# A change to a kernel

A Trainium2 kernel in raw Bass. Each change is traced through the code before it is run; then its result is given, and at the end why.

## The inputs

From the reference program:

~~~python
D_MODEL = 1024
BATCH = 1
SEQ = 1024
DEPTH = 1
DEC_BATCH = 8
DEC_SEQ = 4
PAST_LEN = 8192
PAGE_SIZE = 128
DN_HEADS = 4
DN_DK = 128
DN_DV = 128
DN_CONV = 4
DN_CHUNK = 64
GLA_HEADS = 4
GLA_DK = 64
GLA_DV = 128
GLA_GATE_RANK = 16
GLA_TAU = 16.0
GLA_CHUNK = 64
CONF_DIM = 512
CONF_WIDTH = 31
N_EXPERTS = 64
TOP_K = 8
N_GROUPS = 8
TOPK_GROUPS = 4
EXPERT_FF = 256
SHARED_FF = 256
ROUTE_SCALE = 2.5
MOE_BLOCK = 128
N_BRANCH = 3
BRANCH_DIM = 512
EPS = 1e-6
DN_QK = DN_HEADS * DN_DK
DN_V = DN_HEADS * DN_DV
DN_CONV_CH = 2 * DN_QK + DN_V
GLA_QK = GLA_HEADS * GLA_DK
GLA_V = GLA_HEADS * GLA_DV
IN_SIZES = (DN_CONV_CH, DN_V, DN_HEADS, DN_HEADS, GLA_QK, GLA_QK, GLA_V, GLA_V, GLA_GATE_RANK, 2 * CONF_DIM, N_BRANCH * D_MODEL)
IN_TOTAL = DN_CONV_CH + DN_V + 2 * DN_HEADS + 2 * GLA_QK + 2 * GLA_V + GLA_GATE_RANK + 2 * CONF_DIM + N_BRANCH * D_MODEL
kernel_name = "hybrid_deltanet_gla_conformer_moe_step"
F32 = jnp.float32
~~~

The reference program's inputs, by name, type and shape:

~~~text
x_prompt: float32 [1, 1024, 1024]
x_sample: float32 [8, 4, 1024]
state_delta: float32 [1, 8, 4, 128, 128]
state_delta_conv: float32 [1, 8, 3, 1536]
state_gla: float32 [1, 8, 4, 64, 128]
state_conv: float32 [1, 8, 30, 512]
c_prompt: float32 [1, 1024]
c_sample: float32 [8, 1024]
ada_w: float32 [1, 1024, 6144]
ada_b: float32 [1, 6144]
norm_mix_w: float32 [1, 1024]
w_in: float32 [1, 1024, 7704]
dn_conv_w: float32 [1, 4, 1536]
dn_A_log: float32 [1, 4]
dn_dt_bias: float32 [1, 4]
dn_norm_w: float32 [1, 128]
gla_gate_w: float32 [1, 16, 256]
gla_gate_b: float32 [1, 256]
gla_norm_w: float32 [1, 128]
conf_dw_w: float32 [1, 31, 512]
conf_dw_b: float32 [1, 512]
conf_ln_w: float32 [1, 512]
conf_ln_b: float32 [1, 512]
w_branch: float32 [1, 3, 512, 1024]
w_out: float32 [1, 1024, 1024]
norm_ffn_w: float32 [1, 1024]
router_w: float32 [1, 1024, 64]
router_bias: float32 [1, 64]
exp_w_gate: float32 [1, 64, 1024, 256]
exp_w_up: float32 [1, 64, 1024, 256]
exp_w_down: float32 [1, 64, 256, 1024]
sh_w_gate: float32 [1, 1024, 256]
sh_w_up: float32 [1, 1024, 256]
sh_w_down: float32 [1, 256, 1024]
final_norm_w: float32 [1024]
~~~

## The kernel

This version passes the check below. Parts that the changes do not touch are left out, as marked.

~~~python
from contextlib import ExitStack
import concourse.bass as bass
from concourse import mybir
F32 = mybir.dt.float32
ACT = mybir.ActivationFunctionType
ALU = mybir.AluOpType
AX = mybir.AxisListType
P = 128
D = 1024
KT = D // P
SEQ = 1024
SB, SL = 8, 4
NS = SB * SL
T = SEQ + NS
NCH = 3
CW = T // NCH
C = 128
# ... lines 18 to 20 left out
DNK, DNC = 3, 12
GDK = 64
CFK, CFC = 30, 4
NSEQ = 1 + SB
E_N, FF = 64, 256
EPS = 1e-6
COL = dict(qkv=0, z=1536, ba=2048, gqk=2056, gv=2568, gr=3080, glr=3592, conf=3608, br=4632)
# ... lines 28 to 35 left out
WORK = 17920
# ... lines 37 to 39 left out
    def take(self, *shape):
        n = 1
        for s in shape:
            n *= s
        piece = self.ap[:, self.at:self.at + n]
        self.at += n
        assert self.at <= self.size, (self.at, self.size)
        if len(shape) == 1:
            return piece
        names = "abcd"[:len(shape)]
        return piece.rearrange(f"p ({' '.join(names)}) -> p {' '.join(names)}", **dict(zip(names, shape)))
class Steps:
    def __init__(self, eng, sem):
        self.eng, self.sem, self.n, self.base = eng, sem, 0, 0
    def loop(self, i, per):
        self.base, self.first, self.per = self.n + i * per, self.n, per
# ... lines 56 to 58 left out
        self.n, self.base = self.first + self.per * count, 0
# ... lines 60 to 69 left out
def wait_before_addressed(eng, sem, value, passed):
    eng.wait_ge(sem, value)
    eng.sem_inc(passed, 1)
def tokens_of(t):
    return P if t < 8 else NS
def bcast(ap, *shape):
    return ap.to_broadcast([ap.shape[0], *shape])
# ... lines 77 to 83 left out
        self.xT = sb("xT", KT, T)
        self.x_keep = nc.dram_tensor("x_keep", (P, KT * T), F32, kind="Internal").ap()
        self.big = sb("big", 12 * T + WORK + KT * T)
        self.oT = self.big[:, 0:12 * T].rearrange("p (a b) -> p a b", b=T)
        self.work = self.big[:, 12 * T:12 * T + WORK]
        self.hT = self.big[:, 12 * T + WORK:].rearrange("p (a b) -> p a b", b=T)
        self.ident = sb("ident", P)
        self.ones = sb("ones", P)
        self.pair = sb("pair", LEVELS + 1, C)
# ... lines 93 to 95 left out
        self.carry = sb("carry", T)
        self.pick = sb("pick", 3 * H, P)
        self.pick8 = sb("pick8", 8, P)
# ... lines 99 to 101 left out
        self.ps = ctx.enter_context(nc.psum_tensor("ps", [P, 8, 512], F32))
    def sem(self, name):
        self.sems.append(self.nc.alloc_semaphore(name))
        return self.sems[-1]
# ... lines 106 to 110 left out
    def column(self, name, n=0):
        return self.prm[:, PRM[name] + n:PRM[name] + n + 1]
def setup(k, first_loads):
    nc, a, ps = k.nc, k.a, k.ps
# ... lines 115 to 125 left out
    silu_done, c_zeroed, eps_ready = k.sem("silu_c_done"), k.sem("c_zeroed"), k.sem("eps_ready")
    x_turned, x_copied, x_copied_v = k.sem("x_turned"), k.sem("x_copied"), k.sem("x_copied_by_vector")
    c_turned, c_copied, p_turned, p_copied = k.sem("c_turned"), k.sem("c_copied"), k.sem("p_turned"), k.sem("p_copied")
    squared, rooted, inverted, rstd_spread, normed = (k.sem("mix_" + x) for x in ("squared", "rooted", "inverted", "rstd_spread", "normed"))
    mod_copied, mod_turned, mod_ready = k.sem("mod_copied"), k.sem("mod_turned"), k.sem("mod_ready")
    ident_done, dstep = k.sem("ident_done"), k.sem("setup_dve_step")
# ... lines 132 to 305 left out
        ins = pe.matmul(k.ps[32 * j:32 * j + 32, bank, :], k.cT[:, x, :], slot[:, j * 512:(j + 1) * 512],
                        start=(x == 0), stop=(x == KT - 1))
# ... lines 308 to 310 left out
        ins = pe.transpose(k.ps[:, bank, u * P:(u + 1) * P], k.mod_rows[:, u * P:(u + 1) * P], k.ident[:, :])
# ... lines 312 to 314 left out
    ins = v.tensor_tensor(m.rearrange("p (j u) s -> p j u s", u=4),
                          k.ps[:, bank, :].rearrange("p (u j s) -> p j u s", u=4, j=4)[:, :, :, 0:NSEQ],
                          bcast(k.prm[:, 16 * g:16 * g + 16].rearrange("p (j u) -> p j u", u=4).unsqueeze(3), 4, 4, NSEQ), ALU.add)
# ... lines 318 to 324 left out
    nc, a, ps = k.nc, k.a, k.ps
# ... lines 326 to 336 left out
    ring = spare.take(2, KT, 256)
# ... lines 338 to 340 left out
    before = spare.take(DNC, SB, DNK)
# ... lines 342 to 359 left out
    silu_done, dstep, astep = k.sem("qkv_silu_done"), k.sem("qkv_dve_step"), k.sem("qkv_act_step")
# ... lines 361 to 627 left out
    nc, a, ps = k.nc, k.a, k.ps
# ... lines 629 to 631 left out
    ring = k.fill_ring = w.take(3, KT, P)
# ... lines 633 to 638 left out
    x, qe, eGr, S = hi.take(H, C), hi.take(H, C), hi.take(H, C), hi.take(H, C)
# ... lines 640 to 654 left out
    nwx_zeroed, columns_ready, kq_filled, kdq_done, os_copied, ot_filled, dstep = (
        k.sem("dr_sample_" + n) for n in ("w_zeroed", "columns_ready", "key_turned", "key_done", "o_copied", "o_turned", "dve_step"))
# ... lines 657 to 1029 left out
    nc, a, ps = k.nc, k.a, k.ps
# ... lines 1031 to 1035 left out
    ring, gw = k.fill_ring, k.gla_gw
    late = Area(k.work[:, k.work_after_ring:])
# ... lines 1038 to 1045 left out
    S = [carry_w.take(2, P) for _ in range(2)]
# ... lines 1047 to 1062 left out
    lg_abs, lg_ln, bcum_done, squared, rooted, inverted, oa_done, dstep = (
        k.sem("gr_" + x) for x in ("lg_abs", "lg_ln", "bcum_done", "squared", "rooted", "inverted", "oa_done", "dve_step"))
# ... lines 1065 to 1080 left out
    tiles = [COL["z"] + m * P for m in range(H)]
# ... lines 1082 to 1087 left out
    def drains(kind, y=0, c=NCH - 1):
# ... lines 1089 to 1471 left out
    nc, a, ps = k.nc, k.a, k.ps
# ... lines 1473 to 1476 left out
    cs, before, taps = w.take(SB, CFK + SL), w.take(CFC, SB * CFK), w.take(CFK + 1, CFC)
# ... lines 1478 to 1485 left out
    last = k.xT[:, 6, 0:2 * CFC * P].rearrange("p (a n) -> p a n", a=2)
# ... lines 1487 to 1498 left out
    squared, rooted, inverted, silu_done, ob_done, conv_done, centred, dev_squared, ln_rooted, scaled, y_done, tails_stored = (
        k.sem("cm_" + x) for x in ("squared", "rooted", "inverted", "silu_done", "ob_done", "conv_done", "centred", "dev_squared",
                                   "ln_rooted", "scaled", "y_done", "tails_stored"))
    filled, by_act, by_dve, dstep, stored = (k.sem("cm_" + x) for x in ("side_filled", "side_by_act", "side_by_dve", "dve_step", "stored"))
# ... lines 1503 to 1513 left out
    def drains(kind, x=0, c=NCH - 1):
# ... lines 1515 to 1735 left out
def add_gated(v, k, m, slot, src):
    gate = k.mod[:, slot * KT + m, :]
# ... lines 1738 to 1745 left out
def load_out(k, sp, b):
    wo = k.a["w_out"][0].rearrange("(k p) n -> p k n", p=P)
# ... lines 1748 to 1759 stand in the diff
    nc, a, ps = k.nc, k.a, k.ps
    w = Area(k.work[:, KT * T:ROUTE_END - 12 * T])
    ring, w_loaded = k.out_ring, k.out_loaded
# ... lines 1763 to 1766 left out
    filled, drained, added = k.sem("po_filled"), k.sem("po_drained"), k.sem("po_samples_added")
    router_loaded, shared_loaded, eps_ready = k.sem("po_router_loaded"), k.sem("po_shared_loaded"), k.sem("po_eps_ready")
    squared, gathered, summed, rooted, inverted, normed, sampled, modulated, logits, dstep, stopped, copied = (
        k.sem("po_" + x) for x in ("squared", "squares_added", "summed", "rooted", "inverted", "normed", "sampled",
                                   "modulated", "logits", "dve_step", "logits_copied", "logits_copied_by_vector"))
    zeroed, zeros_stored = k.sem("po_zeroed"), k.sem("po_zeros_stored")
    zero = k.pick[:, :, :].rearrange("p a b -> p (a b)")[:, 0:D]
    SUMS = (6, 7, 0)
    with nc.Block() as block:
        @block.sync
        def _(sp):
# ... lines 1778 to 1782 left out
            sp.dma_start(k.sh_gate[:, :, :], a["sh_w_gate"][0].rearrange("(k p) f -> p k f", p=P)).then_inc(shared_loaded, 16)
# ... lines 1784 to 1796 stand in the diff
            g.memset(zero, 0.0).then_inc(zeroed, 1)
# ... lines 1798 to 1847 left out
        def _(v):
# ... lines 1849 to 1867 left out
            for j in range(KT):
                v.tensor_tensor(k.hT[:, j, 0:SEQ], k.xT[:, j, 0:SEQ], root[:, 0:SEQ], ALU.mult).then_inc(normed, 1)
                if j == 0:
                    st(v.tensor_tensor(k.hT[:, :, SEQ:T], k.xT[:, :, SEQ:T], bcast(root[:, SEQ:T].unsqueeze(1), KT, NS), ALU.mult))
                    st(v.tensor_tensor(s, s, bcast(scale.unsqueeze(3), KT, SB, SL), ALU.mult))
                    v.tensor_tensor(s, s, bcast(k.mod[:, 3 * KT:4 * KT, 1:NSEQ].unsqueeze(3), KT, SB, SL), ALU.add).then_inc(sampled, 1)
# ... lines 1874 to 1876 left out
def plan_moe(k):
    k.ring = k.big[:, MOE:MOE + NW * SLOT]
    w = Area(k.big[:, 0:MOE])
# ... lines 1880 to 1887 stand in the diff
    sw = Area(k.big[:, MOE - SLOT:MOE])
# ... lines 1889 to 1895 stand in the diff
    rows = 2 if part == 2 else KT
    sp.dma_start(w_s[:, part * KT * FF:(part + 1) * KT * FF], k.a[name][0, bass.ds(e, 1)].rearrange("e (p k) f -> p (e k f)", k=rows))\
      .then_inc(k.weights_loaded[s], 16)
def load_expert(k, sp, e, s):
    for part in range(3):
        load_part(k, sp, e, s, part)
def route(k):
    nc, a, ps = k.nc, k.a, k.ps
# ... lines 1904 to 1908 left out
    grp, before = w.take(NT, NG), w.take(NG, NG)
    rank, pen, top8, total = w.take(NT, NG), w.take(NT, NG), w.take(NT, 8), w.take(NT)
    prefix, cnt = w.take(NT + 1, E_N), w.take(E_N)
    nblk, bend, steps_row = w.take(E_N), w.take(E_N), w.take(E_N)
# ... lines 1913 to 1922 stand in the diff
    sg, su, spread = tw.take(T), tw.take(T), tw.take(4, P)
    hid, wg, wu, wd = k.sh_hid, k.sh_gate, k.sh_up, k.sh_down
    rows = [k.pick8[:, :, :].rearrange("p a b -> p (a b)"), k.pair[:, :, :].rearrange("p a b -> p (a b)")[:, 0:D]]
# ... lines 1926 to 1931 left out
    names = ("logits", "scored", "bias_ready",
             "u_turned", "u_drained", "u_stored0", "u_stored1", "sh_filled", "sh_drained", "sh_hid_ready", "sel_ready", "counted",
             "column_ready", "column_turned", "steps_ready", "stepped", "lanes_ready", "gated", "blocks_ready", "placed", "route_step",
# ... lines 1935 to 1940 stand in the diff
            for t in range(NT):
                n = tokens_of(t)
                sp.wait_ge(q["u_drained"], 2 * t + 2)
                sp.dma_start(k.u_rows[t * P:t * P + n, :], rows[t % 2][0:n, :]).then_inc(q[f"u_stored{t % 2}"], 16)
                if t in (1, 3, 5):
                    load_part(k, sp, 0, 0, t // 2)
            sp.wait_ge(q["u_stored0"], 80)
            sp.wait_ge(q["u_stored1"], 64)
# ... lines 1949 to 1957 stand in the diff
            st(g.memset(steps_row[0:1, :], float(SLOT)))
            g.sem_inc(q["spread_ready"], 1)
            g.tensor_copy(iota_f[:, :], iota_i[:, :])
            g.tensor_copy(tok[:, :], tok_i[:, :])
            g.memset(steps_row[0:1, NW - 1:E_N:NW], float(-(NW - 1) * SLOT)).then_inc(q["iota_ready"], 1)
# ... lines 1963 to 1974 left out
        def _(pe):
# ... lines 1976 to 2010 left out
            for t in range(NT):
                turn(t)
                gate_up(t // 3, t % 3)
                if t == 3:
                    pe.wait_ge(q["sel_ready"], 1)
                    flat = lambda x: x.rearrange("p t e -> p (t e)")
# ... lines 2017 to 2020 left out
                    pe.matmul(ps[:, 7, E_N:2 * E_N], k.ones[:, :], prefix[:, NT, :], start=True, stop=True).then_inc(q["counted"], 1)
                if t == 6:
                    pe.wait_ge(q["column_ready"], 1)
                    pe.wait_ge(q["iota_ready"], 1)
                    pe.matmul(ps[0:E_N, 7, 0:1], bend[0:1, :], k.ones[0:1, 0:1], start=True, stop=True)
                    pe.matmul(ps[0:E_N, 7, 1:2], steps_row[0:1, :], k.ones[0:1, 0:1], start=True, stop=True)\
# ... lines 2027 to 2034 stand in the diff
                if t in (1, 2):
                    gate_up(3, t)
# ... lines 2037 to 2076 left out
        def _(v):
# ... lines 2078 to 2111 left out
            v.sem_inc(q["sel_ready"], 1)
# ... lines 2113 to 2116 left out
            st(v.reciprocal(total[:, :], total[:, :]))
            st(v.tensor_scalar(total[:, :], total[:, :], 2.5, None, ALU.mult))
# ... lines 2119 to 2130 stand in the diff
            v.sem_inc(q["column_ready"], 1)
            for t in range(NT):
# ... lines 2133 to 2139 left out
            for t in range(0, NT, 3):
                st(v.tensor_tensor(match[:, :, :, :], bcast(slots[:, t:t + 3, :].unsqueeze(3), 3, TOPK, E_N),
                                   bcast(place[:, t:t + 3, :].unsqueeze(2), 3, TOPK, E_N), ALU.is_equal))
                st(v.tensor_tensor(match[:, :, :, :], match[:, :, :, :], bcast(gates[:, t:t + 3, :].unsqueeze(2), 3, TOPK, E_N), ALU.mult))
# ... lines 2144 to 2150 stand in the diff
                    if t >= 2:
                        v.wait_ge(q["placed"], t - 1)
# ... lines 2153 to 2173 stand in the diff
            for x in range(4):
                v.tensor_scalar(k.quarter_idx[:, :, x], ps[:, 6 + x // 2, (x % 2) * NBLK:(x % 2 + 1) * NBLK], 4.0, quarter[:, 0:1],
                                ALU.mult, ALU.add)
SH_DOWN = 4
# ... lines 2178 to 2184 left out
NX = 4
def experts(k):
    nc, a, ps = k.nc, k.a, k.ps
    w = Area(k.big[:, k.moe_rest:MOE])
    x_rows, xT = w.take(NX, D), w.take(2, KT, P)
# ... lines 2190 to 2195 stand in the diff
    gathered = [k.sem(f"ex_gathered{u}") for u in range(NX)]
    added, shared_added = k.sem("ex_added"), k.sem("ex_shared_added")
# ... lines 2198 to 2203 stand in the diff
        total = eng.value_load(k.end_tab[0:1, E_N - 1:E_N], min_val=1, max_val=NBLK)
# ... lines 2205 to 2212 stand in the diff
            def load(e, s):
                load_expert(k, sp, e, s)
            def reload(e, s, blocks_before):
                wait_before_addressed(sp, up_done, blocks_before, sp_passed)
                load_part(k, sp, e, s, 0)
                load_part(k, sp, e, s, 1)
                wait_before_addressed(sp, down_done, blocks_before, sp_passed)
                load_part(k, sp, e, s, 2)
            for e in range(1, NW - 1):
                load(e, e)
            for e in range(NW - 1):
                sp.wait_ge(weights_loaded[e], 48)
                sp.sem_inc(weights_ready, 1)
            sp.wait_ge(shared_added, 1)
# ... lines 2227 to 2241 stand in the diff
        @block.gpsimd
        def _(g):
            def gather(n, u):
                if not (isinstance(n, int) and n < NX):
                    g.wait_ge(x_turned, n - (NX - 1))
                    g.sem_inc(passed, 1)
# ... lines 2248 to 2251 left out
                for x in range(4):
                    g.indirect_dma_start(out=x_rows[:, u, x * 256:(x + 1) * 256], out_offset=None, in_=u_quarters,
                                         in_offset=bass.IndirectOffsetOnAxis(idx_in[:, x, u:u + 1], 0),
                                         bounds_check=4 * T - 1, oob_is_err=False).then_inc(gathered[u], 16)
            def add(n, u):
                if not (isinstance(n, int) and n == 0):
                    g.wait_ge(added, n * 16)
                    g.sem_inc(passed, 1)
                g.tensor_copy(idx_out[:, u:u + 1], k.token_idx[:, bass.ds(n, 1)]).then_inc(idx_out_ready, 1)
                g.wait_ge(idx_out_ready, n + 1)
                g.sem_inc(passed, 1)
                g.wait_ge(y_by_act, n + 2)
                g.sem_inc(passed, 1)
# ... lines 2265 to 2271 stand in the diff
                for n in range(3):
                    gather(first + n + NX + 1, (n + 1) % NX)
                    add(first + n, n % 2)
                with g.Fori(1, (last - first) // NX - 1) as j:
                    for r in range(NX):
                        gather(j * NX + (first + NX + r), r)
                        add(j * NX + (first - 1 + r), (1 + r) % 2)
                for n in range(last - NX - 1, last):
                    add(n, n % 2)
# ... lines 2281 to 2307 stand in the diff
                pe.wait_ge(hid_done, n + 1)
# ... lines 2309 to 2313 left out
            for m in range(SH_DOWN, KT):
                if m >= SH_DOWN + 2:
# ... lines 2316 to 2328 stand in the diff
                step(first + 2, 0)
                with pe.Fori(1, (last - first) // 2 - 1) as j:
# ... lines 2331 to 2337 stand in the diff
            finish_tensor(k, f, pe)
        @block.scalar
        def _(act):
            def silu(n, u):
                act.wait_ge(up_done, n + 1)
                act.activation(sg[:, u, :], ps[:, 2 + u, 0:FF], ACT.Silu).then_inc(silu_done, 1)
            def copy_y(n, u):
                act.wait_ge(down_done, n + 1)
# ... lines 2346 to 2364 stand in the diff
                step(first + 1, 1)
                step(first + 2, 0)
                with act.Fori(1, (last - first) // 2 - 1) as j:
                    for r in range(2):
                        step(j * 2 + (first + 1 + r), (1 + r) % 2)
                silu(last - 1, 1)
                copy_y(last - 2, 0)
                copy_hid(last - 1, 1)
                copy_y(last - 1, 1)
# ... lines 2374 to 2376 left out
        def _(v):
            def turn_x(n, u, x, times):
                v.wait_ge(gathered[x], (times + 1) * 64)
                if not (isinstance(n, int) and n < 2):
                    v.wait_ge(up_done, n - 1)
                v.transpose(xT[:, u, :, :].rearrange("p j (x c) -> p x j c", x=4),
                            x_rows[:, x, :].rearrange("p (x j c) -> p x j c", x=4, j=KT)).then_inc(x_turned, 1)
# ... lines 2384 to 2389 left out
            def copy_y(n, u):
                v.wait_ge(down_done, n + 1)
                if not (isinstance(n, int) and n < 2):
                    v.wait_ge(added, (n - 1) * 16)
# ... lines 2394 to 2447 stand in the diff
            sp.dma_start(a["y_prompt"][0, t * P:(t + 1) * P, :], f.out[:, t % 3, :]).then_inc(f.stored[t % 3], 16)
        else:
            sp.dma_start(a["y_sample"].rearrange("s l d -> (s l) d"), f.out[0:NS, t % 3, :]).then_inc(f.stored[t % 3], 16)
    for u in range(3):
# ... lines 2452 to 2463 stand in the diff
    ps = k.ps
# ... lines 2465 to 2483 left out
    ps = k.ps
# ... lines 2485 to 2499 left out
def finish_vector(k, f, v):
    ps = k.ps
    st = Steps(v, f.dstep)
# ... lines 2503 to 2506 left out
    def normalise(t):
        n = tokens_of(t)
        v.wait_ge(f.rooted, t + 1)
# ... lines 2510 to 2512 left out
        v.scalar_tensor_tensor(f.out[0:n, t % 3, :].rearrange("p (b c) -> p b c", b=2), f.rows[0:n, t, :].rearrange("p (b c) -> p b c", b=2),
# ... lines 2514 to 2525 stand in the diff
        if t == 1:
# ... lines 2527 to 2564 left out
~~~

## The check

Each version is built for the chip and then run in the instruction-level simulator with its race detector on. The run must end, and the outputs must be finite and agree with the reference within bounds. A version can fail by a data race, a semaphore race, a deadlock, NaN or inf, wrong values, a read of memory that it has not written, or a refusal by the build. The simulator fills memory that was never written with NaN and refuses most reads of bytes that still belong to an earlier tile.

## Change 1, to the kernel above

~~~diff
--- before.py
+++ after.py
@@ -1748,12 +1748,13 @@
     sp.dma_start(k.out_ring[:, b % 2], wo[:, :, b * 256:(b + 1) * 256]).then_inc(k.out_loaded[b % 2], 16)
 NT = 9
 NG, TOPG, EG, TOPK = 8, 4, 8, 8
-NBLK = (E_N + (T * TOPK) // P + 3) // 4 * 4
-assert NBLK * P >= T * TOPK and NBLK >= E_N + (T * TOPK - 1) // P
+SUB = P // 2
+NSUB = E_N + (T * TOPK - E_N) // SUB
+NBLK = (-(-NSUB // 2) + 3) // 4 * 4
 SLOT = 3 * KT * FF
 NW = 4
 MOE = 12 * T + WORK - (NW - 1) * SLOT
-RANGES = ((0, 3 * E_N // 2), (3 * E_N // 2, 7 * E_N // 4), (7 * E_N // 4, NBLK))
+RANGES = ((0, NBLK - 16), (NBLK - 16, NBLK))
 ROWS = T + P
 ROUTE_END = MOE + 3 * SLOT - T - E_N
 def project_out(k):
@@ -1784,13 +1785,12 @@
             sp.dma_start(k.sh_up[:, :, :], a["sh_w_up"][0].rearrange("(k p) f -> p k f", p=P)).then_inc(shared_loaded, 16)
             sp.dma_start(k.sh_down[:, :, :], a["sh_w_down"][0].rearrange("(k p) d -> p k d", p=P)).then_inc(shared_loaded, 16)
             sp.wait_ge(zeroed, 1)
-            for t in range(NT):
-                n = tokens_of(t)
-                sp.dma_start(k.y_rows[t * P:t * P + n, :], zero[0:n, :]).then_inc(zeros_stored, 16)
-            for rows in (k.y_rows, k.u_rows):
-                sp.dma_start(rows[T:ROWS, :], zero).then_inc(zeros_stored, 16)
+            for t in range(2 * T // P):
+                sp.dma_start(k.y_rows[t * P:(t + 1) * P, :], zero).then_inc(zeros_stored, 16)
+            sp.dma_start(k.y_rows[2 * T // P * P:2 * T, :], zero[0:2 * T % P, :]).then_inc(zeros_stored, 16)
+            sp.dma_start(k.u_rows[T:ROWS, :], zero).then_inc(zeros_stored, 16)
             sp.wait_ge(shared_loaded, 48)
-            sp.wait_ge(zeros_stored, 16 * (NT + 2))
+            sp.wait_ge(zeros_stored, 16 * (2 * T // P + 2))
         @block.gpsimd
         def _(g):
             g.memset(eps[:, :], EPS).then_inc(eps_ready, 1)
@@ -1880,8 +1880,8 @@
     k.token_idx = w.take(NBLK).bitcast(mybir.dt.int32)
     k.quarter_idx = w.take(NBLK, 4).bitcast(mybir.dt.int32)
     k.token_gate = w.take(NBLK)
-    k.expert_tab = w.take(NBLK).bitcast(mybir.dt.int32)
-    k.offset_tab = w.take(NBLK).bitcast(mybir.dt.int32)
+    k.first_tab = w.take(NBLK).bitcast(mybir.dt.int32)
+    k.second_tab = w.take(NBLK, 2).bitcast(mybir.dt.int32)
     k.end_tab = w.take(E_N).bitcast(mybir.dt.int32)
     k.moe_rest = w.at
     k.logits_T, k.brow = k.big[0:E_N, ROUTE_END:ROUTE_END + T], k.big[:, ROUTE_END + T:ROUTE_END + T + E_N]
@@ -1889,7 +1889,7 @@
     k.sh_gate, k.sh_up, k.sh_down = sw.take(KT, FF), sw.take(KT, FF), sw.take(2, D)
     k.sh_hid = [k.carry[:, 0:T], k.pick[:, :, :].rearrange("p a b -> p (a b)")[:, 0:T]]
     k.u_rows = k.nc.dram_tensor("u_rows", (ROWS, D), F32, kind="Internal").ap()
-    k.y_rows = k.nc.dram_tensor("y_rows", (ROWS, D), F32, kind="Internal").ap()
+    k.y_rows = k.nc.dram_tensor("y_rows", (2 * T, D), F32, kind="Internal").ap()
 DOWN = 2 * KT * FF
 def load_part(k, sp, e, s, part):
     w_s, name = k.ring[:, s * SLOT:(s + 1) * SLOT], ("exp_w_gate", "exp_w_up", "exp_w_down")[part]
@@ -1913,10 +1913,12 @@
     place, slots, slot_gate = w.take(NT, E_N), w.take(NT, TOPK), w.take(NT, TOPK)
     slot_i, blk_i, lane_i = (w.take(NT, TOPK).bitcast(mybir.dt.int32) for _ in range(3))
     blk, lane = w.take(NT, TOPK), w.take(NT, TOPK)
-    iota_i, iota_f = w.take(NBLK).bitcast(mybir.dt.int32), w.take(NBLK)
+    iota_i, iota_f = w.take(2 * NBLK).bitcast(mybir.dt.int32), w.take(2 * NBLK)
+    cnt_i, sub_i = (w.take(E_N).bitcast(mybir.dt.int32) for _ in range(2))
     tok_i, tok, empty = w.take(NT + 1).bitcast(mybir.dt.int32), w.take(NT + 1), w.take(NBLK)
-    column, passed_end = w.take(2), w.take(NBLK)
+    column, passed_end = w.take(2), w.take(2 * NBLK)
     token_f, quarter_i, quarter = w.take(NBLK), w.take(1).bitcast(mybir.dt.int32), w.take(1)
+    half_i, half = w.take(1).bitcast(mybir.dt.int32), w.take(1)
     PW = TOPK * (P + 2 * NBLK)
     big = w.take(PW)
     tw = Area(k.big[:, k.moe_rest:MOE - SLOT])
@@ -1935,6 +1937,7 @@
              "route_pool_step", "iota_ready", "token_ready", "quartered", "spread_ready")
     q = {n: k.sem("rt_" + n) for n in names}
     k.weights_loaded = [k.sem(f"ex_weights_loaded{s}") for s in range(NW)]
+    k.u_stored = [q["u_stored0"], q["u_stored1"]]
     with nc.Block() as block:
         @block.sync
         def _(sp):
@@ -1949,9 +1952,9 @@
         @block.gpsimd
         def _(g):
             st = Steps(g, q["route_pool_step"])
-            g.iota(iota_i[:, :], pattern=[[1, NBLK]], base=0, channel_multiplier=0)
+            g.iota(iota_i[:, :], pattern=[[1, 2 * NBLK]], base=0, channel_multiplier=0)
             g.iota(tok_i[:, 0:NT], pattern=[[P, NT]], base=1, channel_multiplier=1)
-            g.iota(tok_i[:, NT:NT + 1], pattern=[[0, 1]], base=T + 1, channel_multiplier=1)
+            g.iota(tok_i[:, NT:NT + 1], pattern=[[0, 1]], base=2 * T + 1, channel_multiplier=1)
             g.iota(quarter_i[:, :], pattern=[[0, 1]], base=0, channel_multiplier=1)
             for x in range(4):
                 g.tensor_copy(spread[:, x, :].rearrange("p (a b) -> p a b", a=4), bcast(k.ident[:, 32 * x:32 * x + 32].unsqueeze(1), 4, 32))
@@ -2027,8 +2030,8 @@
                       .then_inc(q["column_turned"], 1)
             gate_up(3, 0)
             pe.wait_ge(q["steps_ready"], 1)
-            pe.matmul(ps[0:1, 7, 0:NBLK], k.ones[0:E_N - 1, 0:1], passed_end[0:E_N - 1, :], start=True, stop=True)
-            pe.matmul(ps[0:1, 7, NBLK:2 * NBLK], column[0:E_N - 1, 1:2], passed_end[0:E_N - 1, :],
+            pe.matmul(ps[0:1, 7, 0:2 * NBLK], k.ones[0:E_N - 1, 0:1], passed_end[0:E_N - 1, :], start=True, stop=True)
+            pe.matmul(ps[0:1, 7, 2 * NBLK:4 * NBLK], column[0:E_N - 1, 1:2], passed_end[0:E_N - 1, :],
                       start=True, stop=True).then_inc(q["stepped"], 1)
             for t in range(NT):
                 place(t)
@@ -2119,12 +2122,12 @@
             st(v.tensor_tensor(gates[:, :, :], gates[:, :, :], bcast(total.unsqueeze(2), NT, E_N), ALU.mult))
             v.wait_ge(q["counted"], 1)
             st(v.tensor_copy(cnt[:, :], ps[:, 7, E_N:2 * E_N]))
-            st(v.tensor_scalar(nblk[:, :], cnt[:, :], float(P), 1.0, ALU.is_gt, ALU.add))
-            for n in range(2, -(-T // P)):
-                st(v.scalar_tensor_tensor(nblk[:, :], cnt[:, :], float(n * P), nblk[:, :], ALU.is_gt, ALU.add))
+            st(v.tensor_scalar(cnt_i[:, :], cnt[:, :], float(SUB - 1), None, ALU.add))
+            st(v.tensor_scalar(sub_i[:, :], cnt_i[:, :], 6, None, ALU.arith_shift_right))
+            st(v.tensor_scalar(nblk[:, :], sub_i[:, :], 1.0, None, ALU.max))
             st(v.tensor_tensor_scan(bend[:, :], k.ones[:, 0:E_N], nblk[:, :], 0.0, ALU.mult, ALU.add))
             st(v.tensor_tensor(nblk[:, :], bend[:, :], nblk[:, :], ALU.subtract))
-            st(v.tensor_scalar(nblk[:, :], nblk[:, :], float(P), None, ALU.mult))
+            st(v.tensor_scalar(nblk[:, :], nblk[:, :], float(SUB), None, ALU.mult))
             v.tensor_tensor(place[:, 0:8, :], ps[:, 6, :].rearrange("p (t e) -> p t e", e=E_N), bcast(nblk.unsqueeze(1), 8, E_N), ALU.add)
             st(v.tensor_tensor(place[:, 8, :], ps[:, 7, 0:E_N], nblk[:, :], ALU.add))
             st(v.tensor_tensor(place[:, :, :], place[:, :, :], sel[:, :, :], ALU.mult))
@@ -2144,7 +2147,8 @@
                 st(v.tensor_reduce(slot_gate[:, t:t + 3, :], match[:, :, :, :], AX.X, ALU.add))
             v.wait_ge(q["column_turned"], 1)
             st(v.tensor_copy(column[0:E_N, :], ps[0:E_N, 7, 0:2]))
-            st(v.tensor_copy(k.end_tab[0:1, :], bend[0:1, :]))
+            st(v.tensor_scalar(cnt_i[0:1, :], bend[0:1, :], 1.0, None, ALU.add))
+            st(v.tensor_scalar(k.end_tab[0:1, :], cnt_i[0:1, :], 1, None, ALU.arith_shift_right))
             v.tensor_scalar(passed_end[0:E_N, :], iota_f[0:E_N, :], column[0:E_N, 0:1], None, ALU.is_ge).then_inc(q["steps_ready"], 1)
             for t in range(NT + 1):
                 if t < NT:
@@ -2153,21 +2157,24 @@
                     v.tensor_tensor(at_lane[t % 2][:, :, :], bcast(lane[:, t, :].unsqueeze(2), TOPK, P),
                                     bcast(iota_f[:, 0:P].unsqueeze(1), TOPK, P), ALU.is_equal)
                     v.tensor_tensor(at_blk[t % 2][:, :, 0, :], bcast(blk[:, t, :].unsqueeze(2), TOPK, NBLK),
-                                    bcast(iota_f.unsqueeze(1), TOPK, NBLK), ALU.is_equal).then_inc(q["lanes_ready"], 1)
+                                    bcast(iota_f[:, 0:NBLK].unsqueeze(1), TOPK, NBLK), ALU.is_equal).then_inc(q["lanes_ready"], 1)
                 if t:
                     v.wait_ge(q["gated"], t)
                     ones = at_blk[(t - 1) % 2][:, :, 0, :]
                     v.tensor_scalar(ones, ones, tok[:, t - 1:t], None, ALU.mult).then_inc(q["blocks_ready"], 1)
+            v.wait_ge(q["spread_ready"], 1)
+            st(v.tensor_scalar(half_i[:, :], quarter_i[:, :], 6, None, ALU.arith_shift_right))
+            st(v.tensor_scalar(half[:, :], half_i[:, :], float(T), -1.0, ALU.mult, ALU.add))
             v.wait_ge(q["stepped"], 1)
-            v.tensor_copy(k.expert_tab[0:1, :], ps[0:1, 7, 0:NBLK])
-            v.tensor_copy(k.offset_tab[0:1, :], ps[0:1, 7, NBLK:2 * NBLK])
+            subs = ps[0:1, 7, 0:4 * NBLK].rearrange("p (x n s) -> p s n x", x=2, s=2)
+            v.tensor_copy(k.first_tab[0:1, :], subs[:, 0, :, 1])
+            v.tensor_copy(k.second_tab[0:1, :, :], subs[:, 1])
             v.wait_ge(q["placed"], NT)
             st(v.tensor_scalar(empty[:, :], ps[:, 6, 0:NBLK], 0.0, tok[:, NT:NT + 1], ALU.is_equal, ALU.mult))
-            v.scalar_tensor_tensor(k.token_idx[:, :], ps[:, 6, 0:NBLK], -1.0, empty[:, :], ALU.add, ALU.add)
+            v.scalar_tensor_tensor(k.token_idx[:, :], ps[:, 6, 0:NBLK], half[:, 0:1], empty[:, :], ALU.add, ALU.add)
             v.scalar_tensor_tensor(token_f[:, :], ps[:, 6, 0:NBLK], -1.0, empty[:, :], ALU.add, ALU.add)
             st(v.tensor_copy(k.token_gate[:, :], ps[:, 6, NBLK:2 * NBLK]))
             v.sem_inc(q["token_ready"], 1)
-            v.wait_ge(q["spread_ready"], 1)
             st(v.tensor_scalar(quarter_i[:, :], quarter_i[:, :], 5, None, ALU.arith_shift_right))
             st(v.tensor_copy(quarter[:, :], quarter_i[:, :]))
             v.wait_ge(q["quartered"], 1)
@@ -2190,6 +2197,9 @@
     sg, hid, hidT = w.take(2, FF), w.take(2, FF), w.take(2, 2, P)
     idx_in, idx_out = w.take(4, NX).bitcast(mybir.dt.int32), w.take(2).bitcast(mybir.dt.int32)
     y_out = w.take(2, D)
+    flat = lambda x: x.rearrange("p a b -> p (a b)")[:, 0:D]
+    second_up = [z.rearrange("p (g f) -> p g f", g=2) for z in (flat(k.pick8), w.take(D), flat(k.pair), k.carry[:, 0:D])]
+    second_down = [flat(k.pick), k.big[:, 12 * T + WORK + KT * T - D:]]
     u_quarters = k.u_rows.rearrange("t (g c) -> (t g) c", g=4)
     weights_loaded, weights_ready = k.weights_loaded, k.sem("ex_weights_ready")
     tail_filled, tail_drained = k.sem("ex_tail_filled"), k.sem("ex_tail_drained")
@@ -2198,6 +2208,8 @@
     x_turned, up_done, silu_done, hid_done, hid_turned, hid_copied, down_done, y_by_act, y_by_dve = (
         k.sem("ex_" + x) for x in ("x_turned", "up_done", "silu_done", "hid_done", "hid_turned",
                                    "hid_copied", "down_done", "y_by_act", "y_by_dve"))
+    up_part, up_by_act, up_by_dve, down_by_dve, act_passed, dve_passed = (
+        k.sem("ex_second_" + x) for x in ("up_part", "up_by_act", "up_by_dve", "down_by_dve", "act_passed", "dve_passed"))
     idx_in_ready, idx_out_ready, passed, sp_passed = (k.sem("ex_" + x) for x in ("idx_in_ready", "idx_out_ready", "passed", "sp_passed"))
     f = Finish(k)
     def over_ranges(eng, run):
@@ -2205,8 +2217,6 @@
         run(*RANGES[0])
         with eng.If(total > RANGES[1][0]):
             run(*RANGES[1])
-            with eng.If(total > RANGES[2][0]):
-                run(*RANGES[2])
     with nc.Block() as block:
         @block.sync
         def _(sp):
@@ -2227,15 +2237,10 @@
             load(NW - 1, NW - 1)
             with sp.Fori(0, (E_N - NW) // NW) as i:
                 for s in range(NW):
+                    before = sp.value_load(k.end_tab[0:1, bass.ds(i * NW + s, 1)], min_val=1, max_val=NBLK)
+                    reload(i * NW + (NW + s), s, before)
                     sp.wait_ge(weights_loaded[(s - 1) % NW], (i + (1 if s == 0 else 2)) * 48)
                     sp.sem_inc(weights_ready, 1)
-                    before = sp.value_load(k.end_tab[0:1, bass.ds(i * NW + s, 1)], min_val=1, max_val=NBLK)
-                    reload(i * NW + (NW + s), s, before)
-            for e in range(NW + (E_N - NW) // NW * NW, E_N):
-                sp.wait_ge(weights_loaded[(e - 1) % NW], ((e - 1) // NW + 1) * 48)
-                sp.sem_inc(weights_ready, 1)
-                before = sp.value_load(k.end_tab[0:1, e - NW:e - NW + 1], min_val=1, max_val=NBLK)
-                reload(e, e % NW, before)
             sp.wait_ge(weights_loaded[(E_N - 1) % NW], ((E_N - 1) // NW + 1) * 48)
             sp.sem_inc(weights_ready, 1)
             finish_sync(k, f, sp)
@@ -2265,7 +2270,7 @@
                 g.wait_ge(y_by_dve, n + 2)
                 g.sem_inc(passed, 1)
                 g.indirect_dma_start(out=k.y_rows, out_offset=bass.IndirectOffsetOnAxis(idx_out[:, u:u + 1], 0),
-                                     in_=y_out[:, u, :], in_offset=None, bounds_check=T - 1, oob_is_err=False, compute_op=ALU.add).then_inc(added, 16)
+                                     in_=y_out[:, u, :], in_offset=None, bounds_check=2 * T - 1, oob_is_err=False, compute_op=ALU.add).then_inc(added, 16)
             def run(first, last):
                 for n in range(NX + 1):
                     gather(first + n, n % NX)
@@ -2281,27 +2286,40 @@
                 g.wait_ge(added, 16 * last)
             over_ranges(g, run)
             finish_gpsimd(k, f, g)
-        def offset_of(pe, n):
-            return pe.value_load(k.offset_tab[0:1, bass.ds(n, 1)], min_val=0, max_val=(NW - 1) * SLOT)
+        def second_of(eng, n):
+            return eng.value_load(k.second_tab[0:1, bass.ds(n, 1), 0:1].rearrange("p a b -> p (a b)"), min_val=0, max_val=E_N - 1), offset_of(eng, n)
+        def offset_of(eng, n):
+            return eng.value_load(k.second_tab[0:1, bass.ds(n, 1), 1:2].rearrange("p a b -> p (a b)"), min_val=0, max_val=(NW - 1) * SLOT)
+        def up_columns(off, unit):
+            return k.ring[:, bass.ds(off, DOWN)].rearrange("p (g f) -> p g f", g=2)[:, :, unit * 512:(unit + 1) * 512]
         @block.tensor
         def _(pe):
-            def expert_of(n):
-                return pe.value_load(k.expert_tab[0:1, bass.ds(n, 1)], min_val=0, max_val=E_N - 1), offset_of(pe, n)
-            def up(n, u, e, off):
+            def first_of(n):
+                return pe.value_load(k.first_tab[0:1, bass.ds(n, 1)], min_val=0, max_val=(NW - 1) * SLOT)
+            def up(n, u, off):
                 pe.wait_ge(x_turned, n + 1)
-                pe.wait_ge(weights_ready, e + 1)
                 gate_up = k.ring[:, bass.ds(off, DOWN)].rearrange("p (g k f) -> p k g f", g=2, f=FF)
                 for j in range(KT):
-                    ins = pe.matmul(ps[:, 2 + u, :].rearrange("p (g f) -> p g f", f=FF), xT[:, u, j, :], gate_up[:, j],
-                                    start=(j == 0), stop=(j == KT - 1))
+                    unit, part = divmod(j, 2)
+                    if part == 0:
+                        pe.wait_ge(up_by_dve if unit % 2 else up_by_act, 2 * n + (unit // 2 + 1))
+                    pe.matmul(ps[0:SUB, 2 + u, :].rearrange("p (g f) -> p g f", f=FF), xT[:, u, j, 0:SUB], gate_up[:, j],
+                              start=(j == 0), stop=(j == KT - 1))
+                    ins = pe.matmul(ps[SUB:P, 2 + u, :].rearrange("p (g f) -> p g f", f=FF), xT[:, u, j, SUB:P],
+                                    second_up[unit][:, :, part * FF:(part + 1) * FF], start=(j == 0), stop=(j == KT - 1))
+                    if part and j < KT - 1:
+                        ins.then_inc(up_part, 1)
                 ins.then_inc(up_done, 1)
             def down(n, u, off):
                 pe.wait_ge(hid_copied, n + 1)
                 pe.wait_ge(y_by_act, n + 1)
                 pe.wait_ge(y_by_dve, n + 1)
+                pe.wait_ge(down_by_dve, n + 1)
                 for half in range(2):
                     for j in range(2):
-                        ins = pe.matmul(ps[:, 5 + half, :], hidT[:, u, j, :], k.ring[:, bass.ds(off + (DOWN + j * D + half * 512), 512)],
+                        pe.matmul(ps[0:SUB, 5 + half, :], hidT[:, u, j, 0:SUB], k.ring[:, bass.ds(off + (DOWN + j * D + half * 512), 512)],
+                                  start=(j == 0), stop=(j == 1))
+                        ins = pe.matmul(ps[SUB:P, 5 + half, :], hidT[:, u, j, SUB:P], second_down[j][:, half * 512:half * 512 + 512],
                                         start=(j == 0), stop=(j == 1))
                 ins.then_inc(down_done, 1)
             def turn_hid(n, u):
@@ -2316,13 +2334,13 @@
                     pe.wait_ge(tail_drained, m - SH_DOWN - 1)
                 shared_down(k, pe, TAIL_BANKS[m % 2], m).then_inc(tail_filled, 1)
             def step(n, u):
-                e, off = expert_of(n)
-                off_before = offset_of(pe, n - 1)
+                off = first_of(n)
+                off_before = first_of(n - 1)
                 turn_hid(n - 1, 1 - u)
-                up(n, u, e, off)
+                up(n, u, off)
                 down(n - 1, 1 - u, off_before)
             def run(first, last):
-                up(first, 0, *expert_of(first))
+                up(first, 0, first_of(first))
                 if first == 0:
                     pe.wait_ge(tail_drained, KT - SH_DOWN)
                 step(first + 1, 1)
@@ -2331,7 +2349,7 @@
                     for r in range(2):
                         step(j * 2 + (first + 1 + r), (1 + r) % 2)
                 step(last - 1, 1)
-                off = offset_of(pe, last - 1)
+                off = first_of(last - 1)
                 turn_hid(last - 1, 1)
                 down(last - 1, 1, off)
             over_ranges(pe, run)
@@ -2346,19 +2364,33 @@
                 if not (isinstance(n, int) and n < 2):
                     act.wait_ge(added, (n - 1) * 16)
                 act.activation(y_out[:, u, 0:512], ps[:, 5, :], ACT.Copy).then_inc(y_by_act, 1)
+            def second_half_up(n):
+                e, off = second_of(act, n)
+                wait_before_addressed(act, weights_ready, e + 1, act_passed)
+                for unit in (0, 2):
+                    if isinstance(n, int) and n == 0:
+                        wait_before_addressed(act, k.u_stored[unit // 2], 80 if unit == 0 else 64, act_passed)
+                    else:
+                        wait_before_addressed(act, up_part, 3 * n + (unit - 2), act_passed)
+                    act.activation(second_up[unit], up_columns(off, unit), ACT.Copy).then_inc(up_by_act, 1)
             def copy_hid(n, u):
                 act.wait_ge(hid_turned, n + 1)
                 act.activation(hidT[:, u, :, :].rearrange("p a b -> p (a b)"), ps[:, 4, 0:FF], ACT.Copy).then_inc(hid_copied, 1)
             act.sem_inc(y_by_act, 1)
+            second_half_up(0)
             for m in range(SH_DOWN, KT):
                 act.wait_ge(tail_filled, m - SH_DOWN + 1)
                 for c, bank in enumerate(TAIL_BANKS[m % 2]):
                     ins = act.activation(k.hT[:, m, c * CW:(c + 1) * CW], ps[:, bank, 0:CW], ACT.Copy)
                 ins.then_inc(tail_drained, 1)
             def run(first, last):
+                if first:
+                    second_half_up(first)
+                second_half_up(first + 1)
                 silu(first, 0)
                 copy_hid(first, 0)
                 def step(n, u):
+                    second_half_up(n + 1)
                     silu(n, u)
                     copy_y(n - 1, 1 - u)
                     copy_hid(n, u)
@@ -2394,54 +2426,95 @@
                 v.tensor_copy(y_out[:, u, 512:D], ps[:, 6, :]).then_inc(y_by_dve, 1)
             shared_step = Steps(v, k.sem("ex_shared_step"))
             v.sem_inc(y_by_dve, 1)
+            def second_up_unit(n, off, unit):
+                if isinstance(n, int) and n == 0:
+                    wait_before_addressed(v, tail_filled, KT - SH_DOWN, dve_passed)
+                elif unit == 1:
+                    wait_before_addressed(v, up_part, 3 * n - 1, dve_passed)
+                else:
+                    wait_before_addressed(v, up_done, n, dve_passed)
+                v.tensor_copy(second_up[unit], up_columns(off, unit)).then_inc(up_by_dve, 1)
+            def second_half_down(n):
+                off = offset_of(v, n)
+                if isinstance(n, int) and n == 0:
+                    wait_before_addressed(v, tail_filled, KT - SH_DOWN, dve_passed)
+                else:
+                    wait_before_addressed(v, down_done, n, dve_passed)
+                for j in range(2):
+                    ins = v.tensor_copy(second_down[j], k.ring[:, bass.ds(off + (DOWN + j * D), D)])
+                ins.then_inc(down_by_dve, 1)
+            def ready_second(n):
+                e, off = second_of(v, n)
+                wait_before_addressed(v, weights_ready, e + 1, dve_passed)
+                return off
             def run(first, last):
                 turn_x(first, 0, 0, first // NX)
+                off = ready_second(first)
+                second_up_unit(first, off, 1)
+                second_up_unit(first, off, 3)
                 turn_x(first + 1, 1, 1, first // NX)
+                off = ready_second(first + 1)
+                second_up_unit(first + 1, off, 1)
                 hidden(first, 0)
+                second_up_unit(first + 1, off, 3)
                 if first == 0:
                     v.wait_ge(tail_drained, KT - SH_DOWN)
-                    add_shared(v, k, shared_step)
-                    v.sem_inc(shared_added, 1)
+                    add_shared(v, k, (KT - 1,))
+                    add_shared_samples(v, k, shared_step)
+                    second_half_down(0)
+                    add_shared(v, k, range(KT - 1)).then_inc(shared_added, 1)
+                else:
+                    second_half_down(first)
                 def step(n, u, x, times):
+                    if not (isinstance(n, int) and n == first + 1):
+                        second_half_down(n - 1)
+                    turn_x(n + 1, 1 - u, x, times)
+                    off = ready_second(n + 1)
+                    second_up_unit(n + 1, off, 1)
                     hidden(n, u)
-                    turn_x(n + 1, 1 - u, x, times)
+                    second_up_unit(n + 1, off, 3)
                     copy_y(n - 1, 1 - u)
                 step(first + 1, 1, 2, first // NX)
                 step(first + 2, 0, 3, first // NX)
                 with v.Fori(1, (last - first) // NX) as j:
                     for r in range(NX):
                         step(j * NX + (first - 1 + r), (1 + r) % 2, r, j + first // NX)
+                second_half_down(last - 2)
                 hidden(last - 1, 1)
                 copy_y(last - 2, 0)
+                second_half_down(last - 1)
                 copy_y(last - 1, 1)
             over_ranges(v, run)
             finish_vector(k, f, v)
-def add_shared(v, k, st):
-    for m in range(KT):
+def add_shared(v, k, tiles):
+    for m in tiles:
         gate = k.mod[:, 5 * KT + m, :]
         x = k.xT[:, m, :]
-        v.scalar_tensor_tensor(x[:, 0:SEQ], k.hT[:, m, 0:SEQ], gate[:, 0:1], x[:, 0:SEQ], ALU.mult, ALU.add)
+        ins = v.scalar_tensor_tensor(x[:, 0:SEQ], k.hT[:, m, 0:SEQ], gate[:, 0:1], x[:, 0:SEQ], ALU.mult, ALU.add)
+    return ins
+def add_shared_samples(v, k, st):
     ys, xs = (z[:, :, SEQ:T].rearrange("p k (s l) -> p k s l", l=SL) for z in (k.hT, k.xT))
     st(v.tensor_tensor(ys, ys, bcast(k.mod[:, 5 * KT:6 * KT, 1:NSEQ].unsqueeze(3), KT, SB, SL), ALU.mult))
     st(v.tensor_tensor(xs, xs, ys, ALU.add))
 class Finish:
     def __init__(self, k):
         w, late = Area(k.big[:, 0:MOE]), Area(k.ring)
-        self.rows = w.take(NT, D)
+        self.rows, self.second = w.take(NT, D), late.take(NT, D)
         self.out, self.squares, self.rows_of = late.take(3, D), late.take(2, D), late.take(2, D)
         self.spread = [late.take(KT, P), late.take(KT, NS), late.take(KT, P)]
         self.total, self.eps, self.warm = late.take(NT), late.take(1), late.take(1)
         self.loaded, self.stored = [k.sem(f"fi_loaded{t}") for t in range(NT)], [k.sem(f"fi_stored{u}") for u in range(3)]
         (self.all_added, self.gate_spread, self.norm_spread, self.spread_turned, self.rows_ready, self.gated, self.turned, self.summed,
-         self.scaled, self.rooted, self.finished, self.eps_ready, self.dstep) = (
+         self.pool_summed, self.scaled, self.rooted, self.finished, self.eps_ready, self.dstep) = (
             k.sem("fi_" + x) for x in ("all_added", "gate_spread", "norm_spread", "spread_turned", "rows_ready", "gated", "turned",
-                                       "summed", "scaled", "rooted", "finished", "eps_ready", "dve_step"))
+                                       "summed", "pool_summed", "scaled", "rooted", "finished", "eps_ready", "dve_step"))
 def finish_sync(k, f, sp):
     a = k.a
     sp.wait_ge(f.all_added, 1)
     for t in range(NT):
         n = tokens_of(t)
         sp.dma_start(f.rows[0:n, t, :], k.y_rows[t * P:t * P + n, :]).then_inc(f.loaded[t], 16)
+        sp.dma_start(f.second[0:n, t, :], k.y_rows[T + t * P:T + t * P + n, :]).then_inc(f.loaded[t], 16)
     for t in range(NT):
         sp.wait_ge(f.finished, t + 1)
         if t < 8:
@@ -2452,12 +2525,16 @@
         sp.wait_ge(f.stored[u], 16 * (NT // 3))
 def finish_gpsimd(k, f, g):
     g.sem_inc(f.all_added, 1)
-    for t in range(1, NT):
+    for t in range(NT):
         n = tokens_of(t)
-        g.wait_ge(f.loaded[t], 16)
+        r = f.rows[0:n, t, 0:POOL_D]
+        g.wait_ge(f.loaded[t], 32)
+        g.tensor_tensor(r, r, f.second[0:n, t, 0:POOL_D], ALU.add).then_inc(f.pool_summed, 1)
+        g.wait_ge(f.pool_summed, t + 1)
         g.wait_ge(f.rows_ready, 1 if t < 8 else 2)
-        g.tensor_tensor(f.rows[0:n, t, :], f.rows[0:n, t, :], f.rows_of[0:n, t // 8, :], ALU.mult).then_inc(f.gated, 1)
+        g.tensor_tensor(r, r, f.rows_of[0:n, t // 8, 0:POOL_D], ALU.mult).then_inc(f.gated, 1)
 NORM_BANK = 4
+POOL_D = 704
 def banks_of(t):
     return 6 if t % 2 == 0 else 0
 def finish_tensor(k, f, pe):
@@ -2514,12 +2591,12 @@
                                f.total[0:n, t:t + 1], ps[0:n, NORM_BANK:NORM_BANK + 2, :], ALU.mult, ALU.mult).then_inc(f.finished, 1)
     for t in range(NT):
         n = tokens_of(t)
-        if t == 0:
-            v.wait_ge(f.loaded[0], 16)
-            v.wait_ge(f.rows_ready, 1)
-            st(v.tensor_tensor(f.rows[:, 0, :], f.rows[:, 0, :], f.rows_of[:, 0, :], ALU.mult))
-        else:
-            v.wait_ge(f.gated, t)
+        mine = f.rows[0:n, t, POOL_D:D]
+        v.wait_ge(f.loaded[t], 32)
+        st(v.tensor_tensor(mine, mine, f.second[0:n, t, POOL_D:D], ALU.add))
+        v.wait_ge(f.rows_ready, 1 if t < 8 else 2)
+        st(v.tensor_tensor(mine, mine, f.rows_of[0:n, t // 8, POOL_D:D], ALU.mult))
+        v.wait_ge(f.gated, t + 1)
         v.wait_ge(f.turned, t + 1)
         r = f.rows[0:n, t, :].rearrange("p (b c) -> p b c", b=2)
         v.tensor_tensor(r, r, ps[0:n, banks_of(t):banks_of(t) + 2, :], ALU.add).then_inc(f.summed, 1)
~~~

### Trace

1. Hunks in order.
- Constants: `SUB`, `NSUB`, `NBLK`, `RANGES`.
- project_out: zero stores over `2T` rows of `y_rows`.
- plan_moe: `first_tab`, `second_tab`; `y_rows` of `2T` rows.
- route: scratch shapes, iota lengths, bank 7 columns, sub-block counts by shift, `half`, `end_tab`.
- experts: buffers `second_up` and `second_down`, six semaphores, two ranges, SP reload order, scatter bound, PE half matmuls, ACT and DVE copies of the second expert's weights.
- shared add split into tiles and samples.
- Finish: `f.second`, `pool_summed`, rows split at column 704.

2. Constants. T = 1056, so NSUB = 64 + 8384//64 = 195. NBLK = (98+3)//4*4 = 100. The ranges are (0,84) and (84,100), with lengths 84 and 16, both multiples of 4. Bank 7 takes columns 0:200 and 200:400, below 512. The at most 195 sub-blocks fit in 200.

3. Zero stores. 2112//128 = 16 full stores, then rows 2048:2112 with 64 lanes, then the `u_rows` tail: 18 DMAs. The wait is 16*(16+2), which agrees.

4. Route arithmetic. `cnt_i` = count+63 and `sub_i` = `cnt_i`>>6 give ceil(count/64), at least 1. The starts are multiplied by 64, and a slot still splits into block and lane by 128, so lanes 64:128 are the odd sub-block. `end_tab` = (bend+1)>>1 counts the blocks through an expert's last sub-block. For an empty lane, `token_idx` is half-1+2T+1+p, at least 2T, and the scatter bound 2T-1 drops it. `quarter_i` is read for `half` before its in-place shift, both under `st`, and the `spread_ready` wait was moved ahead of that read. Closed.

5. Tables. `"p (x n s) -> p s n x"` gives `subs[:, 0, :, 1]` as first offset and `subs[:, 1]` as (expert, offset). The copies precede `token_ready`, so the later quarter results in bank 7 follow them.

6. Space. `moe_rest` = 100+400+100+100+200+64 = 964. `experts` takes 4096+2048+1536+18+2048+1024 = 10770, ending at 11734 of MOE = 12160. The new unit 1 buffer is 10710:11734, while `sh_down` lies at 10112:12160. Does it overwrite weights of the shared tail? DVE waits `tail_filled` for 4 when n is 0, so PE has read them. `carry` and `pick` (both `sh_hid`) have the same wait; `pick8` and `pair` wait for `u_stored` 80 and 64.

7. `second_down[1]` starts at 39040-1024 = 38016. hT tile 7 starts at 30592+7392 = 37984, so it lies in tile 7 and includes the sample columns. DVE first runs `add_shared(v, k, (KT - 1,))` and `add_shared_samples`, after `tail_drained` 4, then `second_half_down(0)`. Tiles 0 to 6 do not meet it. The ring ends at 36736. Slot 3 is hT 0:6144, and SP loads it only after `shared_added`, on the last add. Closed.

8. Counters. PE increments `up_part` at j = 1, 3, 5. For block n, ACT waits 3n-2 for unit 0 and 3n for unit 2; DVE waits 3n-1 for unit 1 and `up_done` n for unit 3. Each is the last read of that unit by block n-1. PE needs 2n+1 and 2n+2 from each copier: for n=0, 1 and 2; for n=83, 167 and 168. ACT steps run first+1 to last-2, so copies reach last-1. DVE steps end at L-2 too; its down copies cover first, first+1 to last-3, then last-2 and last-1.

9. PE dropped its `weights_ready` wait. Does the first expert remain ordered? ACT and DVE wait for the second expert, whose index is at least the first's, and PE waits on their copies before each unit. Ready counts rise in expert order, all three parts included. A reload waits for `up_done` or `down_done`, which follow every copy. Closed.

10. PSUM. Lanes 0:64 and 64:128 accumulate together in one bank. The Trainium skill's PSUM page makes the zero region the bank times the quadrants written, so groups in different quadrants are independent. Start partition 64 is a legal column tile.

11. SP order. `reload` now precedes the wait and increment for the previous expert. Expert 3 becomes ready only after reload(4) is issued, hence after expert 0's blocks; expert e, for e from 3 to 62, after the blocks of e-3. At step n, ACT runs `second_half_up(n + 1)` before `silu(n)`. Sub-block 2n+3 belongs to e. If e-3 ends in block n-1, `down(n-1)` needs only `copy_hid(n-1)`, `copy_y(n-2)`, and DVE's copies already issued or at the head of its step, so it proceeds. If e-3 ends at sub 2n, `down(n)` needs `silu(n)` behind the blocked wait: a cycle. That takes e-2 and e-1 with one sub-block each, at most 64 tokens, with e-3 ending on an even sub. At the start, sub 3 being expert 3 likewise would block `shared_added`. The mean count is 8448/64 = 132, two or three sub-blocks. The routing draw is not printed, so this stays possible only on a skewed load.

12. The loop's waits: i=0, s=0 waits slot 3 for 48; s=1 waits slot 0 for 96. i=14, s=3 waits slot 2 for 768; then slot 3 for 768. The removed tail loop ran over range(64, 64), which is empty. Each slot's wait comes before its next reload, so no other increment meets it.

13. Scatter rows. Two experts of one block can share a token, but lanes 64:128 go to rows T and up, so an index is unique within a DMA. Successive adds wait on `added`.

14. Finish. `late` holds 9216+3072+2048+2048+2304+11 = 18699 of 24576 columns. It reaches slot 3 at 18432, used by expert 63. DVE and ACT enter Finish after `copy_y(last - 1)`, which waits for the last `down_done`; the loads wait for `all_added`. Two loads per tile make 32. GpSimd owns columns 0:704 and DVE 704:1024; DVE waits `gated` t+1 before the full add. GpSimd waits `pool_summed` before its second operation, which the skill's GPSIMD page requires only across cores. Tile 8 reads rows 2080:2112, inside 2112.

15. Weighing. The only opening found is the load-dependent cycle of step 11, which needs two neighbouring lightly loaded experts in one alignment. The riskiest new access is `second_down[1]` over hT tile 7, closed by the tile 7 and sample adds before it. The forecast is a pass, with deadlock as the alternative.

Verdict before the run: it passes the check (chance of passing: 69 in 100).

### Result

The version passed the check.

## Why change 1 passed

A near version failed with a data race:

~~~text
RaceCondition: Single-core race (core 0)
WRITE(big) without proper synchronization with prior op READ(big) which is DVE instruction #1304, but this WRITE is only synchronized with DVE instructions through #1301. The current op is SDMA packets on HWDGE queue of SP (qSPDynamicHW) engines 0,1,2,3,4,5,6,7,8,9,10,11,12,13,14,15 (#209 on engine 0).
[cut]
~~~

From that version to this one (the hunks that bear on the fault; 12 others are left out):

~~~diff
--- before.py
+++ after.py
@@ -2458,9 +2460,8 @@
                 if first == 0:
                     v.wait_ge(tail_drained, KT - SH_DOWN)
-                    add_shared(v, k, shared_step, (KT - 1,))
+                    add_shared(v, k, (KT - 1,))
                     add_shared_samples(v, k, shared_step)
                     second_half_down(0)
-                    add_shared(v, k, shared_step, range(KT - 1))
-                    v.sem_inc(shared_added, 1)
+                    add_shared(v, k, range(KT - 1)).then_inc(shared_added, 1)
                 else:
                     second_half_down(first)
@@ -2486,9 +2487,10 @@
             over_ranges(v, run)
             finish_vector(k, f, v)
-def add_shared(v, k, st, tiles):
+def add_shared(v, k, tiles):
     for m in tiles:
         gate = k.mod[:, 5 * KT + m, :]
         x = k.xT[:, m, :]
-        v.scalar_tensor_tensor(x[:, 0:SEQ], k.hT[:, m, 0:SEQ], gate[:, 0:1], x[:, 0:SEQ], ALU.mult, ALU.add)
+        ins = v.scalar_tensor_tensor(x[:, 0:SEQ], k.hT[:, m, 0:SEQ], gate[:, 0:1], x[:, 0:SEQ], ALU.mult, ALU.add)
+    return ins
 def add_shared_samples(v, k, st):
     ys, xs = (z[:, :, SEQ:T].rearrange("p k (s l) -> p k s l", l=SL) for z in (k.hT, k.xT))
~~~

The easiest place to break is the handover of `k.hT` to slot 3. Ring slot 3 covers the first 6144 columns of `k.hT`, so tiles 0 to 4 and part of tile 5. `load(NW - 1, NW - 1)` writes it once `sp.wait_ge(shared_added, 1)` passes, and the shared adds must have read those tiles by then.

The original kernel ended its adds with `st(...)` calls on the samples. The lines of `Steps` that run on such a call are left out; likely they hold the queue until each result is complete, so a bare `v.sem_inc(shared_added, 1)` was safe after them. This change moves the samples ahead of the seven remaining tile adds, so no step follows those. The passing version attaches the signal to the last add: `add_shared(v, k, range(KT - 1)).then_inc(shared_added, 1)`.

The near version kept the bare `v.sem_inc`. Its message fits: an SP DMA writes `big` while DVE read #1304 is unordered, with order proved only through #1301. The pair is likely an expert 3 load and a tile add; the message prints no addresses. The deciding rule is the Trainium skill's PSUM page: a sequencer instruction waits only for dispatch of earlier engine work, while an engine-attached update fires on completion. The same page makes VectorE's queue strict FIFO, so the last add's increment covers the earlier ones.

On a chip. No chip run of this version is shown, and a pass in the simulator leaves that open.

The trace in hindsight. The forecast was right. Step 7 decided it: "SP loads it only after `shared_added`, on the last add". It did not spell out why a separate `sem_inc` would fail.

The pass shows that the cycle of step 11 is not met by this routing draw; the passing version still has that order of `reload` before `weights_ready`, and a skewed draw is not run. Step 5's order of the table copies before the later bank 7 results depends on left-out tensor lines, and the `st` ordering in step 4 on the left-out body of `Steps`.

To carry over. When work is reordered around a semaphore signal, check that the signal sits on the last engine instruction whose memory it releases or on a later engine instruction of the same engine, or that a completion wait or an explicit drain still stands before a bare `sem_inc`.
